# A change to a kernel

A Trainium2 kernel in Tile. Each change is traced through the code before it is run; then its result is given, and at the end why.

## The inputs

From the reference program:

~~~python
D_MODEL = 1024
BATCH = 1
SEQ = 512
DEPTH = 1
EPS = 1e-6
A_GROUPS = 8
A_GROUP_DIM = D_MODEL // A_GROUPS
A_WIDTH = A_GROUPS * A_GROUP_DIM
CHUNK = 128
B_HEADS = 8
B_HEAD_DIM = D_MODEL // 16
B_V_DIM = 2 * B_HEAD_DIM
QK_WIDTH = B_HEADS * 2 * B_HEAD_DIM
B_WIDTH = B_HEADS * B_V_DIM
Q_BLOCK = 128
IN_COLS = 2 * A_WIDTH + 2 * QK_WIDTH + B_WIDTH
N_GROUPS = 4
EXPERTS_PER_GROUP = 8
N_EXPERTS = N_GROUPS * EXPERTS_PER_GROUP
TOP_K = 2
D_EXPERT = D_MODEL // 4
MOE_BLOCK = 128
CHUNK_2 = 64
SB_BLOCK = 128
DN_HEADS = 4
DN_DK = 128
DN_DV = 128
DN_CONV = 4
SB_HEADS = 8
SB_DH = 64
DN_WIDTH = DN_HEADS * DN_DV
SB_WIDTH = SB_HEADS * SB_DH
N_BRANCH = 2
A_QKV1 = 2 * DN_HEADS * DN_DK + DN_WIDTH
A_Z1 = A_QKV1 + DN_WIDTH
A_B1 = A_Z1 + DN_HEADS
A_A1 = A_B1 + DN_HEADS
B_QKV1 = A_A1 + 3 * SB_WIDTH
B_Z1 = B_QKV1 + SB_WIDTH
G1 = B_Z1 + N_BRANCH * D_MODEL
PROJ_WIDTH = G1
_drawn_inputs = setup_inputs
def setup_inputs(seed=0):
    out = dict(first_inputs(seed))
    for name, value in second_inputs(seed + 1).items():
        if name != "x":
            out[name + "_2"] = value
    return out
def setup_inputs(seed=0):
    import zlib
    import numpy as np
    out = dict(_drawn_inputs(seed))
    spreads = {}
    factors = {'v_norm_g': 3.841,
     'b_s': 3.051,
     'q_norm_g': 4.395,
     'k_norm_g': 2.943,
     'lambda_k1': 5.281,
     'lambda_q2': 5.657,
     'sub_norm_g': 4.047,
     'b_gate': 3.865,
     'b_rg': 6.009,
     'b_re': 4.889,
     'norm_gain_2': 5.877,
     'b_gate_2': 8.0,
     'dn_out_gain_2': 8.0,
     'sb_q_gain_2': 8.0,
     'sb_k_gain_2': 8.0}
    for name, (base, spread) in spreads.items():
        noise = np.random.default_rng([zlib.crc32(name.encode()), seed]).standard_normal(out[name].shape)
        drawn = base * np.exp(spread * noise) if base else spread * noise
        out[name] = __import__('jax').numpy.asarray(drawn.astype(out[name].dtype))
    for name, factor in factors.items():
        out[name] = (out[name] * factor).astype(out[name].dtype)
    return out
~~~

## The kernel

This version passes the check below. Parts that the changes do not touch are left out, as marked.

~~~python
import math
from contextlib import ExitStack, contextmanager, nullcontext
import concourse.bass as bass
import concourse.tile as tile
from concourse import mybir
from concourse._compat import with_exitstack
from concourse.masks import make_identity
F = mybir.dt.float32
R = mybir.dt.float32r
I32 = mybir.dt.int32
BF = mybir.dt.bfloat16
AF = mybir.ActivationFunctionType
OP = mybir.AluOpType
AX = mybir.AxisListType
PSUM = bass.MemoryType.PSUM
P = 128
# ... lines 17 to 23 left out
    K.tc.cur_priority = value
    yield
    K.tc.cur_priority = old
def rsqrt_newton(K, out, src, scale, n, tag, eng=None):
# ... lines 28 to 32 left out
    nc.vector.tensor_scalar(v, src, scale, EPS, op0=OP.mult, op1=OP.add)
    ti = t.bitcast(I32)
    nc.vector.tensor_scalar(ti, v.bitcast(I32), 1, None, op0=OP.logical_shift_right)
    nc.vector.tensor_scalar(y.bitcast(I32), ti, -1.0, float(0x5F3759DF), op0=OP.mult, op1=OP.add)
    for it in range(3):
        eng.tensor_mul(t, y, y)
        eng.tensor_mul(t, t, v)
        eng.tensor_scalar(t, t, -0.5, 1.5, op0=OP.mult, op1=OP.add)
        eng.tensor_mul(out if it == 2 else y, t, y)
def split_scaled(K, H, L, src, gain):
    K.nc.scalar.activation(H, src, AF.Copy, scale=gain)
    K.nc.vector.scalar_tensor_tensor(L, src, gain, H.bitcast(F), op0=OP.mult, op1=OP.subtract)
def split_plain(K, H, L, src):
    K.nc.scalar.copy(H, src)
    return K.nc.vector.tensor_sub(L, src, H.bitcast(F))
def load_w(K, W, n0, width, nk, name, hook=None):
    parts = []
    for q in range(0, nk, 4):
        raw = K.wp.tile([P, 4, width], F, name=f"raw_{name}_{q}", tag="raw", bufs=K.nraw)
        K.nc.sync.dma_start(raw, W[q * P:(q + 4) * P, n0:n0 + width].rearrange("(c p) n -> p c n", p=P))
# ... lines 53 to 56 left out
def dense(K, xs, W, n0, nk, evac, name, stationary="x", width=512, hook=None):
    nc = K.nc
    raws = load_w(K, W, n0, width, nk, name, hook)
    acc = [K.psd.tile([P, 512], F, name=f"acc_{name}_{t}", tag="acc") for t in range(4)]
    for k in range(0, nk, 2):
        wH = K.wp.tile([P, 2, width], R, name=f"wH_{name}_{k}", tag="wH", bufs=K.nwh)
        wL = K.wp.tile([P, 2, width], R, name=f"wL_{name}_{k}", tag="wL", bufs=K.nwh)
        split_plain(K, wH, wL, raws[k // 4][:, k % 4:k % 4 + 2])
        for kk in range(2):
            d = k + kk
            H, L = xs(d)
            for t in range(4):
                ts = slice(t * P, t * P + P)
                s, e = d == 0, d == nk - 1
                if stationary == "x":
                    nc.tensor.matmul(acc[t][:, :width], H[:, ts], wH[:, kk], start=s, stop=False)
                    nc.tensor.matmul(acc[t][:, :width], H[:, ts], wL[:, kk], start=False, stop=False)
                    nc.tensor.matmul(acc[t][:, :width], L[:, ts], wH[:, kk], start=False, stop=e)
                else:
                    nc.tensor.matmul(acc[t], wH[:, kk, ts], H, start=s, stop=False)
                    nc.tensor.matmul(acc[t], wH[:, kk, ts], L, start=False, stop=False)
                    nc.tensor.matmul(acc[t], wL[:, kk, ts], H, start=False, stop=e)
    for t in range(4):
        evac(t, acc[t])
def transpose_x(K, x, rcol, gcol, hs, name):
    nc = K.nc
    src = [K.t8.tile([P, 4, 512], F, name=f"xn_{name}{n}", tag="t8") for n in range(2)]
# ... lines 84 to 86 left out
    for d in range(8):
# ... lines 88 to 90 left out
        H, L = hs(d)
        split_scaled(K, H, L, ps, gcol[:, d:d + 1])
def row_rms(K, src, out, name):
    nc = K.nc
    ss = K.sm.tile([P, 4, 2], F, name=f"ss_{name}", tag="ss")
    for t in range(4):
        for half in range(2):
            junk = K.sp.tile([P, 512], F, name=f"junk_{name}_{half}_{t}", tag="junk", bufs=2)
            nc.scalar.activation(junk, src[half][:, t], AF.Square, accum_out=ss[:, t, half:half + 1])
# ... lines 100 to 112 left out
        K.c_off[key] = (cols, off)
# ... lines 114 to 117 left out
def consts_early(K, I):
    K.ident = K.cp.tile([P, P], F, name="ident")
    make_identity(K.nc, K.ident)
    K.c_off = {}
# ... lines 122 to 124 left out
    K.cc = colf
    const_cols(K, I, "a", [("g1", I["norm1_g"][0].rearrange("(c p) -> c p", p=P))], K.nc.scalar)
def consts(K, I):
# ... lines 128 to 130 left out
    const_cols(K, I, "b", [
        ("gq", I["q_norm_g"]), ("gk", I["k_norm_g"]), ("gsub", I["sub_norm_g"]), ("gv", I["v_norm_g"][0]),
        ("bg", seg("b_gate")), ("g2", seg("norm2_g")), ("g3", seg("norm_gain_2")), ("bg2", seg("b_gate_2")),
        ("gdn", I["dn_out_gain_2"]), ("cw", I["conv_w_2"][0].rearrange("k (c p) -> (k c) p", p=P)),
        ("gsq", I["sb_q_gain_2"]), ("gsk", I["sb_k_gain_2"])], nc.sync)
    for key, n, f in (("gq", 1, 0.125), ("gsq", 1, 0.125), ("gsub", 1, 0.8), ("gdn", 1, 0.5), ("bg", 16, 0.5),
                      ("bg2", 16, 0.5)):
        nc.vector.tensor_scalar_mul(K.cc(key, 0, n), K.cc(key, 0, n), f)
def alibi(K):
    nc = K.nc
    base_i = K.sp.tile([P, 512], I32, name="base_i", tag="junk", bufs=2)
# ... lines 142 to 147 left out
def neg_lambda(K, I):
    nc = K.nc
    lamv = K.sp.tile([P, 4, 64], F, name="lamv", tag="junk", bufs=2)
    for j, nm in enumerate(("lambda_q1", "lambda_k1", "lambda_q2", "lambda_k2")):
# ... lines 152 to 155 left out
    nc.vector.tensor_reduce(ls, lp, axis=AX.X, op=OP.add)
    nc.scalar.activation(ls, ls, AF.Exp)
    nlam = K.sm.tile([P, 1], F, name="nlam")
    nc.vector.scalar_tensor_tensor(nlam, ls[:, 1:2], -0.2, ls[:, 0:1], op0=OP.add, op1=OP.subtract)
    return nlam
def first_attention(K, I, hs, filler):
# ... lines 162 to 164 left out
    def load_half(hh):
        tok = {}
        ssq = {}
        for nm, n0 in (("q", 2048), ("k", 3072)):
            T = K.t8.tile([P, 4, 512], F, name=f"{nm}tok{hh}", tag="t8")
            ss = K.sm.tile([P, 4, 8], F, name=f"ss{nm}{hh}")
            def ev(t, acc, T=T, ss=ss, nm=nm):
                nc.scalar.copy(T[:, t], acc)
                junk = K.sp.tile([P, 512], F, name=f"jk{nm}{hh}{t}", tag="junk", bufs=2)
                nc.scalar.activation(junk, acc, AF.Square)
                nc.vector.tensor_reduce(ss[:, t], junk.rearrange("p (g d) -> p g d", d=64), axis=AX.X, op=OP.add)
            dense(K, hs, w_in, n0 + 512 * hh, 8, ev, f"{nm}{hh}")
# ... lines 177 to 185 left out
        V = K.t8.tile([P, 4, 512], F, name=f"vtok{hh}", tag="t8")
        def evv(t, acc):
            if t % 2:
                nc.scalar.copy(V[:, t], acc)
            else:
                nc.vector.tensor_copy(V[:, t], acc)
        dense(K, hs, w_in, 4096 + 512 * hh, 8, evv, f"v{hh}")
        return tok["q"], tok["k"], V
    def scores(hh, j, Q, Kt):
# ... lines 195 to 197 left out
        for i, (src, g) in enumerate(((Q, "gq"), (Kt, "gk"))):
# ... lines 199 to 201 left out
            split_scaled(K, qk[:, 2 * i], qk[:, 2 * i + 1], ps, K.cc(g))
        bias = K.sp.tile([P, 512], F, name=f"bias{h}", tag="bias", bufs=2)
        nc.vector.tensor_scalar_mul(bias, base, 2.0 ** -(h + 1))
# ... lines 205 to 208 left out
        for b in range(4):
            Ln = P * (b + 1)
            for c in range(2):
# ... lines 212 to 214 left out
                nc.tensor.matmul(ps[:, :Ln], qk[rs, 0, bs], qk[rs, 2, :Ln], start=True, stop=False)
                nc.tensor.matmul(ps[:, :Ln], qk[rs, 0, bs], qk[rs, 3, :Ln], start=False, stop=False)
                nc.tensor.matmul(ps[:, :Ln], qk[rs, 1, bs], qk[rs, 2, :Ln], start=False, stop=True)
                nc.vector.tensor_tensor_reduce(
                    out=s[:, c, offs[b]:offs[b] + Ln], in0=ps[:, :Ln], in1=bias[:, 512 - Ln:],
                    op0=OP.add, op1=OP.max, scale=1.0, scalar=-3.0e38, accum_out=mx[:, b, c:c + 1])
        nc.vector.tensor_scalar_mul(mx, mx, -1.0)
        for b in range(4):
            for c in range(2):
                sl = s[:, c, offs[b]:offs[b] + P * (b + 1)]
                nc.scalar.activation(sl, sl, AF.Exp, bias=mx[:, b, c:c + 1], accum_out=sums[:, c, b:b + 1])
# ... lines 226 to 228 left out
        nc.vector.scalar_tensor_tensor(coef, sums[:, 0], K.nlam, rec[:, 1], op0=OP.mult, op1=OP.mult)
        return h, cs, s, rec, coef, offs
    def mix(st, V, O):
        h, cs, s, rec, coef, offs = st
        pso = K.psb.tile([P, 4, P], F, name=f"pso{h}", tag="ob", bufs=1)
        for b in range(4):
            sl = slice(offs[b], offs[b] + P * (b + 1))
            nc.vector.scalar_tensor_tensor(s[:, 0, sl], s[:, 1, sl], coef[:, b:b + 1], s[:, 0, sl],
                                           op0=OP.mult, op1=OP.add)
# ... lines 238 to 241 left out
            if b % 2:
                nc.scalar.copy(aT[:, :b + 1], pst[:, :b + 1])
# ... lines 244 to 248 left out
    def finish(hh, O):
        ss = K.sm.tile([P, 4, 4], F, name=f"sso{hh}")
        for t in range(4):
            junk = K.sp.tile([P, 512], F, name=f"jo{hh}{t}", tag="jo", bufs=1)
            nc.scalar.activation(junk, O[:, t], AF.Square)
            nc.vector.tensor_reduce(ss[:, t], junk.rearrange("p (g d) -> p g d", d=P), axis=AX.X, op=OP.add)
# ... lines 255 to 259 left out
    def yb_half(hh, O):
        H = K.t8.tile([P, 4, 512], R, name=f"ybH{hh}", tag="t8")
        L = K.t8.tile([P, 4, 512], R, name=f"ybL{hh}", tag="t8")
        for j in range(4):
# ... lines 264 to 266 left out
            split_scaled(K, H[:, j], L[:, j], ps, K.cc("gsub"))
        return H, L
    halves = []
    tok = load_half(0)
    for hh in range(2):
# ... lines 272 to 274 left out
        if True:
            O = K.t8.tile([P, 4, 512], F, name=f"otok{hh}", tag="t8")
# ... lines 277 to 284 left out
        K.tc.cur_priority = p0 + 20000
        tok = nxt
    return halves, nxt
def gate_values(K, I, hs):
    nc = K.nc
    Vs = []
    for n in range(2):
        V = K.t8.tile([P, 4, 512], F, name=f"va{n}", tag="t8")
        ss = K.sm.tile([P, 4, 4], F, name=f"ssva{n}")
        def ev(t, acc):
            nc.scalar.copy(V[:, t], acc)
            junk = K.sp.tile([P, 512], F, name=f"jva{n}{t}", tag="junk", bufs=2)
            nc.scalar.activation(junk, acc, AF.Square)
            nc.vector.tensor_reduce(ss[:, t], junk.rearrange("p (g d) -> p g d", d=P), axis=AX.X, op=OP.add)
        dense(K, hs, I["w_in"][0], 1024 + 512 * n, 8, ev, f"va{n}")
# ... lines 300 to 306 left out
def gating(K, I, hs, Vs):
# ... lines 308 to 312 left out
    for q in range(2):
# ... lines 314 to 316 left out
        nc.scalar.copy(wsT[:, 4 * q:4 * q + 4], ps)
# ... lines 318 to 320 left out
    for n in range(2):
        z = K.sp.tile([P, 4, 512], F, name=f"z{n}", tag="s", bufs=2)
        for gg in range(4):
# ... lines 324 to 327 left out
            nc.vector.scalar_tensor_tensor(
                z[:, gg].rearrange("p (t s) -> p t s", s=P), ps, K.cc("gv", g),
                wb[:, 1, g:g + 1].to_broadcast((P, 4, P)), op0=OP.mult, op1=OP.add)
        H = K.t8.tile([P, 4, 512], R, name=f"yaH{n}", tag="t8")
        L = K.t8.tile([P, 4, 512], R, name=f"yaL{n}", tag="t8")
        def evu(t, acc):
            nc.vector.tensor_mul(z[:, t], acc, z[:, t])
            split_plain(K, H[:, t], L[:, t], z[:, t])
        dense(K, hs, I["w_in"][0], 512 * n, 8, evu, f"u{n}", stationary="w")
        ya.append((H, L))
    return ya
def gate_unit(K, hs, Wg, g0, bkey, n, br, pool, tag):
    nc = K.nc
    g = pool.tile([P, 4, 512], F, name=f"g_{bkey}{br}{n}", tag=tag)
    def evg(t, acc):
        with after(K):
            nc.scalar.activation(g[:, t], acc, AF.Tanh, bias=K.cc(bkey, 8 * br + 4 * n + t), scale=0.5)
        nc.vector.tensor_scalar(g[:, t], g[:, t], 0.5, 0.5, op0=OP.mult, op1=OP.add)
    dense(K, hs, Wg, g0 + 1024 * br + 512 * n, 8, evg, f"g{bkey}{br}{n}", stationary="w")
    return g
def up_unit(K, ys, Wu, nk, g, m, bkey, n, br):
    nc = K.nc
    def evu(t, acc):
        if br == 0:
# ... lines 352 to 355 left out
    dense(K, ys, Wu, 512 * n, nk, evu, f"up{bkey}{br}{n}", stationary="w")
def split_merged(K, ms, bkey):
    out = []
    for n in range(2):
        H = K.t8.tile([P, 4, 512], R, name=f"mH_{bkey}{n}", tag="t8")
        L = K.t8.tile([P, 4, 512], R, name=f"mL_{bkey}{n}", tag="t8")
        for t in range(0, 4, 2):
            split_plain(K, H[:, t:t + 2], L[:, t:t + 2], ms[n][:, t:t + 2])
        out.append((H, L))
# ... lines 365 to 367 left out
def first_block(K, I, dbg):
# ... lines 369 to 371 left out
    for half in range(2):
        t = K.t8.tile([P, 4, 512], F, name=f"x{half}", tag="t8")
# ... lines 374 to 377 left out
    K.alibi = alibi(K)
# ... lines 379 to 381 left out
    for half in range(2):
        h.append((K.t8.tile([P, 4, 512], R, name=f"hH{half}", tag="t8"),
                  K.t8.tile([P, 4, 512], R, name=f"hL{half}", tag="t8")))
    hs = sel(h)
    transpose_x(K, xs, r, K.cc("g1", 0, 8), hs, "h1")
    yb, Vs = first_attention(K, I, hs, lambda: gate_values(K, I, hs))
    consts2(K)
    router_consts(K)
    ya = gating(K, I, hs, Vs)
    ms = []
    for n in range(2):
        m = K.sp.tile([P, 4, 512], F, name=f"m1{n}", tag="s", bufs=2)
        for br, (ys, Wu) in enumerate(((ya, "w_up_a"), (yb, "w_up_b"))):
            g = gate_unit(K, hs, I["w_gate"][0], 0, "bg", n, br, K.t8r, "t8r")
            up_unit(K, sel(ys), I[Wu][0], 8, g, m, "bg", n, br)
# ... lines 397 to 399 left out
def out_and_logits(K, I, m, xr):
# ... lines 401 to 404 left out
    nc.vector.tensor_mul(wr, wr, bcast3(K.cc("g2", 0, 8), 36))
    K.br = K.cp.tile([P, 36], F, name="br")
    nc.scalar.dma_start(K.br[:, 0:4], I["b_rg"].to_broadcast((P, 4)))
    nc.scalar.dma_start(K.br[:, 4:36], I["b_re"].to_broadcast((P, 32)))
    gg = K.t8r.tile([P, 2, 1024], F, name="g2b", tag="t8r")
    K.g2b = gg[:, 0]
    nc.scalar.dma_start(K.g2b, I["norm2_g"].to_broadcast((P, 1024)))
    G2 = K.t8r.tile([P, 2, 1024], F, name="G2", tag="t8r")
    K.Gs = [G2[:, 0], G2[:, 1], gg[:, 1]]
    for G in K.Gs:
        nc.gpsimd.memset(G, 0.0)
    K.h2d = K.dp.tile([512, 1024], F, name="x1d")
    K.ss2 = K.sm.tile([P, 4, 2], F, name="ss_n2")
    K.pre = {}
    def prefetch(e):
        K.pre[e] = moe_weights(K, I, e)
    x1, K.lgh = [], []
    for n in range(2):
        xo = K.t8.tile([P, 4, 512], F, name=f"x1_{n}", tag="t8")
        nc.gpsimd.dma_start(xo, xr[:, :, 512 * n:512 * n + 512])
        if m is not None:
            def ev(t, acc):
                nc.vector.tensor_add(xo[:, t], acc, xo[:, t])
            dense(K, sel(m), I["w_out"][0], 512 * n, 8, ev, f"o1{n}", hook=lambda: prefetch(0) if n else None)
# ... lines 429 to 433 left out
        for d in range(4):
# ... lines 435 to 437 left out
            if d % 2:
                nc.scalar.copy(xT[:, d], ps)
            else:
                nc.vector.tensor_copy(xT[:, d], ps)
        for t in range(4):
            junk = K.sp.tile([P, 512], F, name=f"jn2{n}{t}", tag="jo", bufs=1)
            nc.scalar.activation(junk, xo[:, t], AF.Square, accum_out=K.ss2[:, t, n:n + 1])
# ... lines 445 to 459 left out
        K.lgh = lgh
# ... lines 461 to 463 left out
def router_consts(K):
    nc, V = K.nc, K.nc.vector
    it = K.sp.tile([P, 2, P], I32, name="it", tag="junk", bufs=2)
# ... lines 467 to 469 left out
    K.slot = K.cp.tile([P, P], F, name="slot")
    V.tensor_copy(K.slot, it[:, 0])
    K.pj = K.cp.tile([P, 9], F, name="pj")
    V.tensor_copy(K.pj, it[:, 1, 0:9])
    pf = K.pj[:, 0:1]
    K.mh = K.cp.tile([P, 2], F, name="mh")
    V.tensor_scalar(K.mh[:, 0:1], pf, 64.0, None, op0=OP.is_lt)
    V.tensor_scalar(K.mh[:, 1:2], pf, 64.0, None, op0=OP.is_ge)
    K.Cb = K.cp.tile([P, 4, 16, 7], BF, name="Cb")
# ... lines 479 to 481 left out
    K.ustr = K.cp.tile([P, 2, P], BF, name="ustr")
    V.tensor_sub(K.ustr[:, 0], K.uinc, K.ident)
    V.tensor_copy(K.ustr[:, 1], K.ones)
    K.JJ = K.cp.tile([P, 64], F, name="JJ")
    V.tensor_add(K.JJ, K.ident[:, 0:64], K.ident[:, 64:128])
def router(K):
# ... lines 488 to 503 left out
    V = nc.vector
# ... lines 505 to 508 left out
    V.tensor_add(lg, lg, bc(K.br.unsqueeze(1), (4, 36)))
# ... lines 510 to 512 left out
        V.tensor_reduce(mx, src, axis=AX.X, op=OP.max)
        V.tensor_tensor(oh, src, bc(mx.unsqueeze(3), (4, g, n)), op=OP.is_equal)
        V.tensor_mul(oh, oh, bc(jf[:, :n].unsqueeze(1).unsqueeze(1), (4, g, n)))
        V.tensor_reduce(fi, oh, axis=AX.X, op=OP.min)
        V.tensor_tensor(oh, oh, bc(fi.unsqueeze(3), (4, g, n)), op=OP.is_equal)
# ... lines 518 to 523 left out
    V.scalar_tensor_tensor(le2, oh1, NEG, le, op0=OP.mult, op1=OP.add)
# ... lines 525 to 542 left out
    K.posm = K.cp.tile([P, 4, 32], F, name="posm")
    big = tmp(4, 32)
    V.tensor_scalar(big.rearrange("p t e -> p (t e)"), Mv, -1.0e6, 1.0e6, op0=OP.mult, op1=OP.add)
# ... lines 546 to 553 left out
    K.gi = K.cp.tile([P, 16], I32, name="gi")
    K.ti = K.cp.tile([P, 16], I32, name="ti")
    K.rs = K.cp.tile([P, 16], F, name="rslot")
    for k0, nk in ((0, 2), (2, 14)):
        psd = K.psb.tile([P, nk, 7], F, name=f"psdisp{k0}", tag="b", bufs=3)
# ... lines 559 to 570 left out
    K.mxi = K.cp.tile([P, 1], I32, name="mxi")
# ... lines 572 to 574 left out
    nc.scalar.activation(eg, eg, AF.Exp)
    gate = tmp(4)
    V.tensor_reduce(gate, eg, axis=AX.X, op=OP.add)
# ... lines 578 to 581 left out
    V.tensor_reduce(e2, d12, axis=AX.X, op=OP.add)
    nc.scalar.activation(e2, e2, AF.Exp)
# ... lines 584 to 586 left out
    K.cw = K.cp.tile([P, 2, 4], F, name="cw")
    V.tensor_mul(K.cw[:, 0], gate, den)
    V.tensor_mul(K.cw[:, 1], K.cw[:, 0], e2)
def slot_index(K, sb, gi, ti, rs, nk, nm):
    V = K.nc.vector
    f = K.sm.tile([P, 2, nk], F, name=f"sidx{nm}")
    V.scalar_tensor_tensor(f[:, 0], sb[:, :, 1], 128.0, sb[:, :, 0], op0=OP.mult, op1=OP.add)
    V.tensor_scalar(f[:, 0], f[:, 0], 1.0, 4096.0, op0=OP.mult, op1=OP.add)
# ... lines 595 to 597 left out
    V.tensor_scalar(f[:, 1], sb[:, :, 2], K.mh[:, 0:1], None, op0=OP.mult)
    V.scalar_tensor_tensor(f[:, 1], sb[:, :, 3], K.mh[:, 1:2], f[:, 1], op0=OP.mult, op1=OP.add)
    V.scalar_tensor_tensor(f[:, 1], f[:, 0], 2.0, f[:, 1], op0=OP.mult, op1=OP.add)
    V.tensor_copy(ti, f[:, 1])
def moe_weights(K, I, e, dyn=False):
# ... lines 603 to 606 left out
        nm = "d"
# ... lines 608 to 610 left out
        nm = str(e)
    w13 = []
    for q in range(2):
        t = K.t8.tile([P, 4, 512], F, name=f"w13_{nm}_{q}", tag="t8")
# ... lines 615 to 619 left out
        w2 = K.wp.tile([P, 2, 1024], F, name=f"w2_{nm}", tag="raw", bufs=K.nraw)
    else:
        w2 = K.t8.tile([P, 2, 1024], F, name=f"w2_{nm}", tag="t8")
# ... lines 623 to 625 left out
    K.nc.gpsimd.indirect_dma_start(out=G, out_offset=None, in_=K.h2d[:, :],
                                   in_offset=bass.IndirectOffsetOnAxis(ap=idx, axis=0),
                                   bounds_check=511, oob_is_err=False)
def scatter_rows(K, Y, idx):
    K.nc.gpsimd.indirect_dma_start(out=K.yd[:, :], out_offset=bass.IndirectOffsetOnAxis(ap=idx, axis=0),
                                   in_=Y, in_offset=None, bounds_check=1023, oob_is_err=False)
def pack_rows(K, G, rs, nm):
    nc = K.nc
    nc.vector.scalar_tensor_tensor(G, G, rs, K.g2b, op0=OP.mult, op1=OP.mult)
    S = K.sp.tile([P, 8, 2, 2, 64], R, name=f"S{nm}", tag="s", bufs=2)
    for q in range(2):
# ... lines 637 to 639 left out
        H, L = S[:, 4 * q:4 * q + 4, :, 0], S[:, 4 * q:4 * q + 4, :, 1]
        nc.scalar.copy(H, ps)
        nc.vector.tensor_sub(L, ps, H.bitcast(F))
    return S
def expert_in(K, S, js, w13, nm, mid=None):
    nc = K.nc
    acc = [K.psd.tile([P, 512], F, name=f"acc_e{nm}{j}", tag="acc") for j in js]
    for k in range(0, 8, 2):
        wH = K.wp.tile([P, 2, 512], R, name=f"ewH{nm}_{k}", tag="wH", bufs=K.nwh)
        wL = K.wp.tile([P, 2, 512], R, name=f"ewL{nm}_{k}", tag="wL", bufs=K.nwh)
        spl = split_plain(K, wH, wL, w13[k // 4][:, k % 4:k % 4 + 2])
# ... lines 651 to 656 left out
        K.last_in = mm
        if mid is not None and k == 2:
            with K.tc.issue_after(spl.ins), K.tc.issue_after(mm.ins):
                mid()
    out = []
    for a, j in zip(acc, js):
        pre = K.sp.tile([P, 512], F, name=f"pre{nm}{j}", tag="bias", bufs=2)
        nc.scalar.copy(pre, a)
# ... lines 665 to 667 left out
        th = K.sp.tile([P, 2, 64], F, name=f"th{nm}{j}", tag="th", bufs=2)
        nc.scalar.activation(th, pm[:, 0:2], AF.Tanh, scale=0.5)
        hid = K.sp.tile([P, 2, 64], F, name=f"hid{nm}{j}", tag="hid", bufs=2)
        nc.vector.scalar_tensor_tensor(th, th, 1.0, pm[:, 0:2], op0=OP.add, op1=OP.mult)
        nc.vector.scalar_tensor_tensor(hid, th, 0.5, pm[:, 2:4], op0=OP.mult, op1=OP.mult)
        out.append(hid)
    return out
def expert_out(K, po, j, hid, w2):
    for n in range(2):
        for f in range(2):
            K.nc.tensor.matmul(po[n][64 * j:64 * j + 64], hid[:, f], w2[:, f, 512 * n:512 * n + 512],
                               start=(f == 0), stop=(f == 1), tile_position=(0, 64 * j))
def moe(K, I, x1):
# ... lines 681 to 685 left out
    K.yd = K.dp.tile([1024, 1024], F, name="yd")
    def finish(po, Y, idx):
        nc.scalar.copy(Y[:, 0:512], po[0])
        nc.vector.tensor_copy(Y[:, 512:1024], po[1])
        scatter_rows(K, Y, idx)
    def out_tiles(nm):
        po = [K.psd.tile([P, 512], F, name=f"po{nm}_{n}", tag="acc") for n in range(2)]
        Y = K.sp.tile([P, 1024], F, name=f"Y{nm}", tag="aT", bufs=2)
        return po, Y
# ... lines 695 to 702 left out
    for k in range(16):
# ... lines 704 to 710 left out
        po, Y = out_tiles(str(k))
        with tc.issue_after(K.last_in.ins) if k == 15 else nullcontext():
            for j in range(2):
                expert_out(K, po, j, hid[j], ws[j])
        finish(po, Y, K.ti[:, k:k + 1])
    x2 = []
    for n in range(2):
        xo = K.t8.tile([P, 4, 512], F, name=f"x2_{n}", tag="t8")
# ... lines 719 to 722 left out
    for t in range(4):
        y = K.t8.tile([P, 2, 1024], F, name=f"yl{t}", tag="t8")
        nc.sync.dma_start(y, yv[t])
        for n in range(2):
            for i in range(2):
                nc.vector.scalar_tensor_tensor(x2[n][:, t], y[:, i, 512 * n:512 * n + 512], K.cw[:, i, t:t + 1],
                                               x2[n][:, t], op0=OP.mult, op1=OP.add)
    return x2
def overflow(K, I, G, out_tiles, finish):
# ... lines 732 to 738 left out
    with tc.If(rv > 64):
# ... lines 740 to 742 left out
        with tc.For_i(0, 4) as r:
            with tc.For_i(0, 32) as e:
                pe = K.sp.tile([P, 4, 2], F, name="pe", tag="ovp", bufs=1)
                nc.sync.dma_start(pe, pd[bass.ds(e, 1)].rearrange("o p t i -> (o p) t i"))
                nc.vector.tensor_scalar(pe[:, :, 0], pe[:, :, 0], roff, None, op0=OP.add)
# ... lines 748 to 765 left out
                S = pack_rows(K, G, rs, "ov")
                w13, w2 = moe_weights(K, I, e, dyn=True)
                hid = expert_in(K, S, [0, 1], w13, "ov")
                po, Y = out_tiles("ov")
                for j in range(2):
                    expert_out(K, po, j, hid[j], w2)
                finish(po, Y, ti)
            nc.vector.tensor_scalar(roff, roff, -128.0, None, op0=OP.add)
def consts2(K):
    nc = K.nc
    c = K.cp
    K.ones = c.tile([P, P], F, name="ones")
    nc.gpsimd.memset(K.ones, 1.0)
    K.uinc = c.tile([P, P], F, name="uinc")
    nc.gpsimd.affine_select(out=K.uinc, in_=K.ones, pattern=[[1, P]], base=0, channel_multiplier=-1,
                            compare_op=OP.is_ge, fill=0.0)
    up = K.sp.tile([P, P], F, name="upper", tag="junk", bufs=2)
    nc.vector.tensor_sub(up, K.uinc, K.ident)
    K.lmask = c.tile([P, 8, P], F, name="lmask")
# ... lines 785 to 788 left out
    xf = K.sp.tile([P, P], F, name="xf", tag="bias", bufs=2)
    nc.vector.tensor_copy(xf, xi[:, 0])
    for lb in range(7):
        nc.vector.scalar_tensor_tensor(K.lmask[:, lb], xf, float(2 ** lb), up, op0=OP.is_ge, op1=OP.mult)
# ... lines 793 to 797 left out
    K.ntri = c.tile([P, 2, P], R, name="ntri")
    low = K.sp.tile([P, 2, P], F, name="low", tag="junk", bufs=2)
    nc.vector.tensor_scalar(low[:, 0], K.uinc, 1.0, -1.0, op0=OP.mult, op1=OP.add)
    nc.vector.tensor_scalar(low[:, 1], K.ones, -1.0, None, op0=OP.mult)
# ... lines 802 to 804 left out
def delta_inputs(K, I, hs, W):
# ... lines 806 to 808 left out
    for ti, nm in enumerate(("k", "q", "v")):
# ... lines 810 to 812 left out
        T = K.t8.tile([P, 4, 512], F, name=f"tok2{nm}", tag="t8")
        def ev(h, acc, nm=nm, U=U, T=T, col0=col0, ti=ti):
            j0 = col0 // P + h
            y = K.sp.tile([P, 512], F, name=f"cv{nm}{h}", tag="cv", bufs=2)
            th = K.sp.tile([P, 512], F, name=f"cth{nm}{h}", tag="cth", bufs=2)
            nc.scalar.activation(y, acc, AF.Copy, scale=K.cc("cw", 36 + j0))
            nc.vector.tensor_copy(U[:, h, 3:515], acc)
            for j in range(3):
                nc.vector.scalar_tensor_tensor(y, U[:, h, j:j + 512], K.cc("cw", 12 * j + j0), y, op0=OP.mult, op1=OP.add)
            nc.scalar.activation(th, y, AF.Tanh, scale=0.5)
            nc.vector.scalar_tensor_tensor(y, th, 1.0, y, op0=OP.add, op1=OP.mult)
# ... lines 824 to 827 left out
            if nm == "v":
                nc.scalar.activation(dst, ps, AF.Copy, scale=0.5)
            else:
                nc.scalar.copy(dst, ps)
                nc.scalar.activation(th.rearrange("p (t d) -> p t d", d=P), ps, AF.Square)
                nc.vector.tensor_reduce(ss[:, ti, :, h], th.rearrange("p (t d) -> p t d", d=P), axis=AX.X, op=OP.add)
        dense(K, hs, W, col0, 8, ev, f"a{nm}", stationary="w")
# ... lines 835 to 840 left out
def delta_gates(K, I, BA):
# ... lines 842 to 846 left out
    nc.scalar.activation(beta, BA[:, :, 0:4], AF.Tanh, scale=0.5)
    nc.vector.tensor_scalar(beta, beta, 0.5, 0.5, op0=OP.mult, op1=OP.add)
    nc.scalar.activation(al[:, 0], al[:, 0], AF.Exp)
# ... lines 850 to 853 left out
    nc.scalar.activation(l, l, AF.Exp, scale=-1.0)
    nc.scalar.activation(l, l, AF.Ln, bias=1.0)
    g = K.sm.tile([P, 4, 4], F, name="gdel")
    nc.vector.scalar_tensor_tensor(g, a, 0.0, l, op0=OP.max, op1=OP.add)
    nc.vector.scalar_tensor_tensor(g, g, -1.0, al[:, 0:1].to_broadcast((P, 4, 4)), op0=OP.mult, op1=OP.mult)
# ... lines 859 to 867 left out
    nc.scalar.activation(ex, ex, AF.Exp)
    be = K.sm.tile([P, 16], F, name="bexp")
    nc.vector.tensor_mul(be, beta.rearrange("p t h -> p (t h)"), ex[:, 0])
    return beta.rearrange("p t h -> p (t h)"), g, gc, ex, be
def delta_prep(K, t, tok, r, dg, qT, kqT):
    nc = K.nc
    beta, g, gc, ex, be = dg
# ... lines 875 to 882 left out
    for src, dst in ((kn, kT), (qn, qT[:, t])):
# ... lines 884 to 886 left out
        nc.scalar.copy(dst, ps)
    kbe = K.sp.tile([P, 4, P], F, name=f"kbe{t}", tag="kbe", bufs=2)
# ... lines 889 to 897 left out
    nc.scalar.activation(DL, DL, AF.Exp, scale=-1.0)
    nc.scalar.activation(DU, DU, AF.Exp)
# ... lines 900 to 911 left out
    for h in range(4):
        nc.scalar.activation(X[:, h], pk[:, h], AF.Copy, scale=beta[:, 4 * t + h:4 * t + h + 1])
# ... lines 914 to 918 left out
    nc.scalar.copy(MT, pm)
# ... lines 920 to 927 left out
def delta_level(K, st, lb):
# ... lines 929 to 935 left out
    nc.scalar.copy(X, px)
# ... lines 937 to 943 left out
        nc.vector.tensor_sub(T, T, p2)
    nc.vector.tensor_sub(Tt, Tt, p1)
def delta_apply(K, st, wT):
    nc = K.nc
    t = st["t"]
    Tt, vn, kbe = st["W5"][:, 2], st["vn"], st["kbe"]
    pu = K.psb.tile([P, 4, P], F, name=f"psu{t}", tag="b", bufs=3)
    for h in range(4):
        nc.tensor.matmul(pu[:, h], Tt[:, h], vn[:, h], start=True, stop=True)
    nc.scalar.copy(vn, pu)
    pw = K.psb.tile([P, 4, P], F, name=f"psw{t}", tag="b", bufs=3)
    for h in range(4):
        nc.tensor.matmul(pw[:, h], kbe[:, h], Tt[:, h], start=True, stop=True)
    nc.scalar.copy(wT[:, t], pw)
    nc.vector.tensor_mul(st["kn"], st["kn"], bcast3(st["ekd"], P))
def delta_scan(K, tok, dg, qT, wT, kqT, O):
    nc = K.nc
    ex = dg[3]
    S = None
    for t in range(4):
        u = tok["v"][:, t].rearrange("p (h d) -> p h d", d=P)
        kd = tok["k"][:, t].rearrange("p (h d) -> p h d", d=P)
        Ot = O[:, t].rearrange("p (h d) -> p h d", d=P)
        if t:
            pw = K.psb.tile([P, 4, P], F, name=f"psws{t}", tag="b", bufs=3)
            for h in range(4):
                nc.tensor.matmul(pw[:, h], wT[:, t, h], S[:, h], start=True, stop=True)
            nc.vector.tensor_sub(u, u, pw)
            pq = K.psb.tile([P, 4, P], F, name=f"psqs{t}", tag="b", bufs=3)
            for h in range(4):
                nc.tensor.matmul(pq[:, h], qT[:, t, h], S[:, h], start=True, stop=True)
            for h in range(4):
                nc.scalar.activation(Ot[:, h], pq[:, h], AF.Copy, scale=ex[:, 0, 4 * t + h:4 * t + h + 1])
        po = K.psb.tile([P, 4, P], F, name=f"pso2{t}", tag="b", bufs=3)
        for h in range(4):
            nc.tensor.matmul(po[:, h], kqT[:, t, h], u[:, h], start=True, stop=True)
        if t:
            nc.vector.tensor_add(Ot, Ot, po)
        else:
            nc.scalar.copy(Ot, po)
        if t < 3:
            pS = K.psb.tile([P, 4, P], F, name=f"psS{t}", tag="b", bufs=3)
            for h in range(4):
                nc.tensor.matmul(pS[:, h], kd[:, h], u[:, h], start=True, stop=True)
            Sn = K.sp.tile([P, 4, P], F, name=f"S2{t}", tag="kT", bufs=2)
            if t:
                for h in range(4):
                    nc.vector.scalar_tensor_tensor(Sn[:, h], S[:, h], ex[:, 1, 4 * t + h:4 * t + h + 1], pS[:, h],
                                                   op0=OP.mult, op1=OP.add)
            else:
                nc.vector.tensor_copy(Sn, pS)
            S = Sn
def after(K):
    return K.tc.issue_after(K.act_mark.ins) if K.act_mark is not None else nullcontext()
OFFS = [0, 512, 896, 1152]
def stick_qk(K, c2, Q, Kt):
    nc = K.nc
    qk = K.t8r.tile([P, 4, 512], R, name=f"qkbT{c2}", tag="t8r")
    for i, (src, gk) in enumerate(((Q, "gsq"), (Kt, "gsk"))):
        ps = K.psb.tile([P, 512], F, name=f"psqkb{c2}_{i}", tag="b", bufs=3)
        for t in range(4):
            nc.tensor.transpose(ps[:, t * P:t * P + P], src[:, t, c2 * P:c2 * P + P], K.ident)
        split_scaled(K, qk[:, 2 * i], qk[:, 2 * i + 1], ps, K.cc(gk))
    return qk
def stick_keep(K, h, qk):
    nc = K.nc
    hh = h % 2
    rs = slice(64 * hh, 64 * hh + 64)
    HL = K.sp.tile([P, 2, 1280], R, name=f"spHL{h}", tag="s", bufs=2)
    LS = K.sp.tile([P, 1280], F, name=f"LS{h}", tag="kbe", bufs=2)
    for kb in range(4):
        n = 512 - P * kb
        o = slice(OFFS[kb], OFFS[kb] + n)
        ks, qs = slice(kb * P, kb * P + P), slice(kb * P, 512)
        pz = K.psb.tile([P, 512], F, name=f"psz{h}_{kb}", tag="b", bufs=3)
        z = pz[:, :n]
        nc.tensor.matmul(z, qk[rs, 2, ks], qk[rs, 0, qs], start=True, stop=False)
        nc.tensor.matmul(z, qk[rs, 2, ks], qk[rs, 1, qs], start=False, stop=False)
        nc.tensor.matmul(z, qk[rs, 3, ks], qk[rs, 0, qs], start=False, stop=True)
        l = K.sp.tile([P, 512], F, name=f"l{h}_{kb}", tag=("cv", "junk")[kb % 2], bufs=2)[:, :n]
# ... lines 1024 to 1034 stand in the diff
                                compare_op=OP.is_gt, fill=0.0)
        split_plain(K, HL[:, 0, o], HL[:, 1, o], sp)
    return HL, LS
def stick_mix(K, h, st, po, V):
    nc = K.nc
    HL, LS = st
    hh = h % 2
    for kb in range(4):
        n = 512 - P * kb
        o = slice(OFFS[kb], OFFS[kb] + n)
        pr = K.psb.tile([P, 512], F, name=f"psr{h}_{kb}", tag="b", bufs=3)
        for i in range(2):
            nc.tensor.matmul(pr[:, :n], K.ntri[:, 0], HL[:, i, o], start=(i == 0), stop=(i == 1 and kb == 3))
        for k2 in range(kb + 1, 4):
            n2 = 512 - P * k2
            for i in range(2):
# ... lines 1051 to 1063 stand in the diff
        cur = st
        if h < 7:
            c = (h + 1) // 2
            if c not in qks:
                qks[c] = stick_qk(K, c, Q, Kt)
            st = stick_keep(K, h + 1, qks[c])
        if h % 2 == 0:
# ... lines 1071 to 1077 stand in the diff
    r3 = K.sm.tile([P, 4], F, name="r3")
    row_rms(K, x2, r3, "n3")
    for n in range(2):
        nc.sync.dma_start(x2d.rearrange("(t p) d -> p t d", p=P)[:, :, 512 * n:512 * n + 512], x2[n])
    h = []
    for half in range(2):
        h.append((K.t8.tile([P, 4, 512], R, name=f"h3H{half}", tag="t8"),
                  K.t8.tile([P, 4, 512], R, name=f"h3L{half}", tag="t8")))
    hs = sel(h)
    transpose_x(K, x2, r3, K.cc("g3", 0, 8), hs, "h3")
    tok, r = delta_inputs(K, I, hs, W)
    BA = K.sm.tile([P, 4, 8], F, name="BA")
    bt = {}
    ssb = K.sm.tile([P, 2, 4, 8], F, name="ssb")
    def sq(i, t, src):
        junk = K.sp.tile([P, 512], F, name=f"jb{i}{t}", tag="junk", bufs=2)
        nc.scalar.activation(junk, src, AF.Square)
        nc.vector.tensor_reduce(ssb[:, i, t], junk.rearrange("p (g d) -> p g d", d=64), axis=AX.X, op=OP.add)
    Q = K.t8.tile([P, 4, 512], F, name="qbtok", tag="t8")
    def evA(t, acc):
        nc.vector.tensor_copy(BA[:, t], acc[:, 0:8])
        nc.scalar.copy(Q[:, t, 0:252], acc[:, 8:260])
    def evB(t, acc):
        nc.scalar.copy(Q[:, t, 252:512], acc[:, 0:260])
        sq(0, t, Q[:, t])
    dense(K, hs, W, 2048, 8, evA, "qbA", width=260)
    dg = delta_gates(K, I, BA)
    dense(K, hs, W, 2308, 8, evB, "qbB", width=260)
    qT = K.t8.tile([P, 4, 4, P], F, name="qT2", tag="t8")
    wT, kqT = (K.t8r.tile([P, 4, 4, P], F, name=nm, tag="t8r") for nm in ("wT2", "kqT2"))
    p0 = K.tc.cur_priority
    K.tc.cur_priority = p0 + 10000
    Kt = K.t8.tile([P, 4, 512], F, name="kbtok", tag="t8")
    def evK(t, acc):
        nc.scalar.copy(Kt[:, t], acc)
        sq(1, t, acc)
    dense(K, hs, W, 2568, 8, evK, "kb")
    V = K.t8.tile([P, 4, 512], F, name="vbtok", tag="t8")
    dense(K, hs, W, 3080, 8, lambda t, acc: nc.scalar.copy(V[:, t], acc), "vb")
    rb = K.sm.tile([P, 2, 32], F, name="rb2")
    rsqrt_newton(K, rb.rearrange("p a b -> p (a b)"), ssb.rearrange("p a t h -> p (a t h)"), 1.0 / 64, 64, "b2")
    for i, T in enumerate((Q, Kt)):
        for t in range(4):
            v = T[:, t].rearrange("p (g d) -> p g d", d=64)
            nc.vector.tensor_mul(v, v, bcast3(rb[:, i, 8 * t:8 * t + 8], 64))
    def raw_unit(n0, nm):
        Z = K.t8.tile([P, 4, 512], F, name=nm, tag="t8")
        def ev(t, acc):
            if t % 2:
                nc.scalar.copy(Z[:, t], acc)
            else:
# ... lines 1129 to 1140 stand in the diff
            for lb in range(1, 7):
                for st in a:
                    delta_level(K, st, lb)
            for st in a:
                delta_apply(K, st, wT)
        O = tok["q"]
        delta_scan(K, tok, dg, qT, wT, kqT, O)
        sso = K.sm.tile([P, 16], F, name="sso2")
        for t in range(4):
            junk = K.sp.tile([P, 512], F, name=f"jo2{t}", tag="kT", bufs=2)
            nc.scalar.activation(junk, O[:, t], AF.Square)
            nc.vector.tensor_reduce(sso[:, 4 * t:4 * t + 4], junk.rearrange("p (g d) -> p g d", d=P), axis=AX.X, op=OP.add)
        ro = K.sm.tile([P, 16], F, name="ro2")
        rsqrt_newton(K, ro, sso, 1.0 / P, 16, "o2")
        for t in range(4):
            v = O[:, t].rearrange("p (g d) -> p g d", d=P)
            nc.vector.tensor_mul(v, v, bcast3(ro[:, 4 * t:4 * t + 4], P))
        for hd in range(4):
            ps = K.psb.tile([P, 512], F, name=f"psoa{hd}", tag="b", bufs=3)
# ... lines 1160 to 1200 stand in the diff
    out = []
    for n in range(2):
        xo = K.t8.tile([P, 4, 512], F, name=f"xo{n}", tag="t8")
        nc.gpsimd.dma_start(xo, x2d.rearrange("(t p) d -> p t d", p=P)[:, :, 512 * n:512 * n + 512])
        def ev(t, acc):
            nc.vector.tensor_add(xo[:, t], acc, xo[:, t])
        dense(K, sel(m), I["w_out_2"][0], 512 * n, 8, ev, f"o2{n}")
        out.append(xo)
    return out
@with_exitstack
def body(ctx: ExitStack, tc, I, O, dbg=None):
    K = Ctx()
    K.tc, K.nc = tc, tc.nc
    nc = tc.nc
    K.nraw, K.nwh = 2, 2
    K.act_mark = None
    K.cp = ctx.enter_context(tc.tile_pool(name="cp", bufs=1))
    K.wp = ctx.enter_context(tc.tile_pool(name="wp", bufs=2))
    K.t8 = ctx.enter_context(tc.tile_pool(name="t8", bufs=12))
    K.t8r = ctx.enter_context(tc.tile_pool(name="t8r", bufs=2))
    K.psd = ctx.enter_context(tc.tile_pool(name="psd", bufs=4, space=PSUM))
    K.psb = ctx.enter_context(tc.tile_pool(name="psb", bufs=3, space=PSUM))
    K.dp = ctx.enter_context(tc.tile_pool(name="dp", bufs=1, space=bass.MemoryType.DRAM))
    def tok(ap):
        return ap.rearrange("(t p) d -> p t d", p=P)
    def load(name):
        xs = []
        for n in range(2):
            xo = K.t8.tile([P, 4, 512], F, name=f"ld{n}", tag="t8")
            nc.sync.dma_start(xo, tok(I[name])[:, :, 512 * n:512 * n + 512])
            xs.append(xo)
        return xs
    def store(dst, x):
        for n in range(2):
            nc.sync.dma_start(tok(dst)[:, :, 512 * n:512 * n + 512], x[n])
    with ExitStack() as s1:
        K.sm = s1.enter_context(tc.tile_pool(name="sm", bufs=1))
        K.sp = s1.enter_context(tc.tile_pool(name="sp", bufs=2))
        if dbg in ("x2", "b2"):
            consts_early(K, I)
            consts(K, I)
            consts2(K)
            router_consts(K)
            x = load("xin") if dbg == "b2" else out_and_logits(K, I, None, tok(I["xin"]))
        else:
            x = first_block(K, I, dbg)
        if dbg not in ("x1", "b2"):
            x = moe(K, I, x)
    if dbg in ("x1", "x2"):
        store(O, x)
        return
    K.sm = ctx.enter_context(tc.tile_pool(name="sm2", bufs=1))
    K.sp = ctx.enter_context(tc.tile_pool(name="sp2", bufs=2))
    x2d = K.dp.tile([512, 1024], F, name="x2d")
    x = second_block(K, I, x, x2d)
    store(O, x)
_INS = ["x", "norm1_g", "w_in", "v_norm_g", "w_s", "b_s", "q_norm_g", "k_norm_g", "lambda_q1", "lambda_k1",
        "lambda_q2", "lambda_k2", "sub_norm_g", "w_up_a", "w_up_b", "w_gate", "b_gate", "w_out", "norm2_g",
        "w_rg", "b_rg", "w_re", "b_re", "w1", "w3", "w2", "norm_gain_2", "w_in_2", "b_gate_2", "conv_w_2",
        "a_log_2", "dt_bias_2", "dn_out_gain_2", "sb_q_gain_2", "sb_k_gain_2", "w_up_a_2", "w_up_b_2", "w_out_2"]
def kernel(**inputs):
    import numpy as np
    import concourse.bacc as bacc
    from concourse.bass_utils import run_bass_kernel_spmd
    nc = bacc.Bacc("TRN2", target_bir_lowering=False, num_devices=1)
    arrays, aps = {}, {}
    for name in _INS:
        a = np.ascontiguousarray(inputs[name])
        arrays[f"in_{name}"] = a
        aps[name] = nc.dram_tensor(f"in_{name}", a.shape, mybir.dt.from_np(a.dtype), kind="ExternalInput").ap()
    out = nc.dram_tensor("out_0", (1, 512, 1024), F, kind="ExternalOutput").ap()
    with tile.TileContext(nc) as tc:
        body(tc, aps, out[0])
    r = run_bass_kernel_spmd(nc, [arrays], core_ids=[0])
    return np.asarray(r.results[0]["out_0"]).reshape(1, 512, 1024)
~~~

## The check

Each version is built for the chip and then run in the instruction-level simulator with its race detector on. The run must end, and the outputs must be finite and agree with the reference within bounds. A version can fail by a data race, a semaphore race, a deadlock, NaN or inf, wrong values, a read of memory that it has not written, or a refusal by the build. The simulator fills memory that was never written with NaN and refuses most reads of bytes that still belong to an earlier tile. Tile gives a tile its slot at its first write; tiles of one tag take their slots in the order in which the code first writes them, while other ready work may be reordered; a deadlock over slots is found when the kernel is built.

## Change 1, to the kernel above

~~~diff
--- before.py
+++ after.py
@@ -1024,11 +1024,11 @@
         sp = K.sp.tile([P, 512], F, name=f"sp{h}_{kb}", tag=("cth", "kT")[kb % 2], bufs=2)[:, :n]
         ab = nc.scalar.activation(l, z, AF.Abs)
         if h == 0 and kb == 0:
-            with K.tc.issue_after(ab.ins):
+            with K.tc.issue_after(ab.ins), K.tc.issue_after(K.tanh_last.ins):
                 K.act_mark = nc.scalar.preload_act_table_set("natural_log_exp_and_others")
         with after(K):
             nc.scalar.activation(l, l, AF.Exp, scale=-1.0)
-        nc.scalar.activation(l, l, AF.Ln, bias=1.0)
+        K.ln_last = nc.scalar.activation(l, l, AF.Ln, bias=1.0)
         nc.vector.scalar_tensor_tensor(sp, z, 0.0, l, op0=OP.max, op1=OP.add)
         nc.vector.scalar_tensor_tensor(LS[:, o], z, 0.0, l, op0=OP.min, op1=OP.subtract)
         nc.gpsimd.affine_select(out=sp[:, :P], in_=sp[:, :P], pattern=[[1, P]], base=0, channel_multiplier=-1,
@@ -1051,13 +1051,13 @@
                 nc.tensor.matmul(pr[:, n - n2:n], K.ntri[:, 1], HL[:, i, OFFS[k2]:OFFS[k2] + n2],
                                  start=False, stop=(k2 == 3 and i == 1))
         nc.vector.tensor_add(LS[:, o], LS[:, o], pr[:, :n])
-        K.act_last = nc.scalar.activation(LS[:, o], LS[:, o], AF.Exp)
+        nc.scalar.activation(LS[:, o], LS[:, o], AF.Exp)
         dg = LS[:, OFFS[kb]:OFFS[kb] + P]
         nc.gpsimd.affine_select(out=dg, in_=dg, pattern=[[1, P]], base=0, channel_multiplier=-1,
                                 compare_op=OP.is_gt, fill=0.0)
         nc.tensor.matmul(po[64 * hh:64 * hh + 64, P * kb:512], V[:, kb, h * 64:h * 64 + 64], LS[:, o],
                          start=(kb == 0), stop=(kb == 3), tile_position=(0, 64 * hh))
-def stick(K, Q, Kt, V, ob):
+def stick(K, Q, Kt, V, zb):
     qks = {0: stick_qk(K, 0, Q, Kt)}
     st = stick_keep(K, 0, qks[0])
     for h in range(8):
@@ -1071,7 +1071,7 @@
             po = K.psb.tile([P, 512], F, name=f"psob{h}", tag="ob", bufs=1)
         stick_mix(K, h, cur, po, V)
         if h % 2:
-            K.nc.scalar.copy(ob[:, h // 2], po)
+            K.nc.vector.scalar_tensor_tensor(zb[:, h // 2], po, 0.5, zb[:, h // 2], op0=OP.mult, op1=OP.mult)
 def second_block(K, I, x2, x2d):
     nc = K.nc
     W = I["w_in_2"][0]
@@ -1129,12 +1129,15 @@
                 nc.vector.tensor_copy(Z[:, t], acc)
         dense(K, hs, W, n0, 8, ev, nm, stationary="w")
         return Z
-    za = K.t8.tile([P, 4, 512], F, name="za", tag="t8")
-    def evz(t, acc):
-        th = K.sp.tile([P, 512], F, name=f"tha{t}", tag="junk", bufs=2)
-        nc.scalar.activation(th, acc, AF.Tanh, scale=0.5)
-        nc.vector.scalar_tensor_tensor(za[:, t], th, 1.0, acc, op0=OP.add, op1=OP.mult)
-    dense(K, hs, W, 1536, 8, evz, "za", stationary="w")
+    def silu2_unit(n0, nm):
+        z = K.t8.tile([P, 4, 512], F, name=nm, tag="t8")
+        def evz(t, acc):
+            th = K.sp.tile([P, 512], F, name=f"t{nm}{t}", tag="junk", bufs=2)
+            K.tanh_last = nc.scalar.activation(th, acc, AF.Tanh, scale=0.5)
+            nc.vector.scalar_tensor_tensor(z[:, t], th, 1.0, acc, op0=OP.add, op1=OP.mult)
+        dense(K, hs, W, n0, 8, evz, nm, stationary="w")
+        return z
+    za = silu2_unit(1536, "za")
     with prio(K, p0):
         for t in range(0, 4, 2):
             a = [delta_prep(K, u, tok, r, dg, qT, kqT) for u in (t, t + 1)]
@@ -1160,41 +1163,30 @@
             for t in range(4):
                 nc.tensor.transpose(ps[:, t * P:t * P + P], O[:, t, hd * P:hd * P + P], K.ident)
             nc.vector.scalar_tensor_tensor(za[:, hd], ps, K.cc("gdn"), za[:, hd], op0=OP.mult, op1=OP.mult)
+    zb = silu2_unit(3592, "zb")
     K.tc.cur_priority = p0 + 20000
     with prio(K, p0 + 30000):
-        zb = raw_unit(3592, "zb")
-        gates = {(0, br): raw_unit(4104 + 1024 * br, f"gr{br}") for br in range(2)}
-    ob = K.t8.tile([P, 4, 512], F, name="ob", tag="t8")
-    stick(K, Q, Kt, V, ob)
+        gates = {(n, br): raw_unit(4104 + 1024 * br + 512 * n, f"gr{n}{br}") for n, br in ((0, 0), (0, 1), (1, 0))}
+    stick(K, Q, Kt, V, zb)
     K.tc.cur_priority = p0 + 40000
-    K.act_mark = K.act_last
-    def silu2(z, t):
-        th = K.sp.tile([P, 512], F, name=f"thz{t}", tag="junk", bufs=2)
-        with after(K):
-            nc.scalar.activation(th, z[:, t], AF.Tanh, scale=0.5)
-        nc.vector.scalar_tensor_tensor(z[:, t], th, 1.0, z[:, t], op0=OP.add, op1=OP.mult)
-    for c2 in range(4):
-        silu2(zb, c2)
-        nc.vector.scalar_tensor_tensor(zb[:, c2], ob[:, c2], 0.5, zb[:, c2], op0=OP.mult, op1=OP.mult)
-    for br in range(2):
-        g = gates[0, br]
+    K.act_mark = K.ln_last
+    for (n, br), g in gates.items():
         for t in range(4):
             with after(K):
-                nc.scalar.activation(g[:, t], g[:, t], AF.Tanh, bias=K.cc("bg2", 8 * br + t), scale=0.5)
+                nc.scalar.activation(g[:, t], g[:, t], AF.Tanh, bias=K.cc("bg2", 8 * br + 4 * n + t), scale=0.5)
             nc.vector.tensor_scalar(g[:, t], g[:, t], 0.5, 0.5, op0=OP.mult, op1=OP.add)
+    gates[1, 1] = gate_unit(K, hs, W, 4104, "bg2", 1, 1, K.t8, "t8")
     ys = []
     for nm, z in (("oa", za), ("ob", zb)):
         H = K.t8.tile([P, 4, 512], R, name=f"{nm}H", tag="t8")
         L = K.t8.tile([P, 4, 512], R, name=f"{nm}L", tag="t8")
-        for t in range(0, 4, 2):
-            split_plain(K, H[:, t:t + 2], L[:, t:t + 2], z[:, t:t + 2])
+        for t in range(4):
+            split_plain(K, H[:, t], L[:, t], z[:, t])
         ys.append((H, L))
     ms = []
     for n in range(2):
         m = K.sp.tile([P, 4, 512], F, name=f"m2{n}", tag="s", bufs=2)
         for br in range(2):
-            if (n, br) not in gates:
-                gates[n, br] = gate_unit(K, hs, W, 4104, "bg2", n, br, K.t8, "t8")
             up_unit(K, sel([ys[br]]), I[("w_up_a_2", "w_up_b_2")[br]][0], 4, gates[n, br], m, "bg2", n, br)
         ms.append(m)
     m = split_merged(K, ms, "bg2")
~~~

### Trace

1. The hunks, in order.
 - `stick_keep`: the `preload_act_table_set` gets a second issue edge, to `K.tanh_last`. The Ln result is kept as `K.ln_last`.
 - `stick_mix`: the last Exp is no longer stored.
 - `stick`: takes `zb`. The ScalarE copy of `po` (tag "ob") into `ob` becomes a VectorE product into `zb`.
 - `silu2_unit` replaces the inline `za` code and also makes `zb`; tags "t8" and "junk".
 - Tail: the `ob` tile goes. The raw gates are now (0,0), (0,1), (1,0). The mark becomes `ln_last`, `gates[1,1]` comes from `gate_unit` in t8, and the split is per `t`.

2. New names. `K.tanh_last` is written inside `evz`, which `dense` calls for t = 0..3. `zb = silu2_unit(3592, "zb")` is traced before `stick(...)`, so at h=0, kb=0 the name holds the Tanh of zb, t=3. `K.ln_last` is rewritten per (h, kb). The last `stick_keep` is for h=7 (called at h=6, guard `h < 7`), kb=3, and `K.act_mark = K.ln_last` follows `stick`. The old mark was also an activation result used through `.ins`, so the type fits.

3. Does the added edge close a cycle? The preload must follow Abs(h0,kb0) and Tanh(zb,3).
 - Tanh(zb,3) needs an "acc" bank, raw, wH and wL slots, a "junk" slot and the t8 slot of zb.
 - "junk" users before it are the `jb` tiles and the za `th` tiles. Those of `stick` (`l`, kb odd) come after it in code.
 - The four acc tiles of zb follow those of za. `stick` writes no "acc" tile.
 - Abs(h0,kb0) writes a "cv" tile, not junk.
 - The marked Exps are created only from `stick_keep` on, since `K.act_mark = None` in `body` and no printed line sets it sooner. The Exps of `delta_gates` and `delta_prep` therefore carry no such edge.
 All needs of Tanh(zb,3) lie earlier in code than `stick`, so the graph stays acyclic.

4. Can `psz` banks be held against zb? A `psz` tile of tag "b" (3 slots) stays live until `scalar_tensor_tensor(LS[:, o], z, ...)`, which follows Ln, the marked Exp, the preload and finally Tanh(zb,3). The tiles of tag "b" in the delta chain and in `psoa` are written earlier in that tag's order, and the zb matmuls use `psd`. Nothing upstream of zb waits for a "b" slot behind `psz`.

5. t8 slots, 12 of them. Through za: h3H/h3L pairs 4, tok2 k,q,v 3 (7), qbtok 8, qT2 9, kbtok 10, vbtok 11, za 12. The `x2` and `xn` tiles are done after `transpose_x` and the store. Whether the left-out `U` of `delta_inputs` is in t8 is not printed, but its readers finish in that function.
 - zb is the 13th. It needs a release: tok k, tok v and qT end in `delta_scan`, traced before zb. These three serve zb, gr00 and gr01.
 - gr10 takes the slot of O = tok["q"], whose last readers are the `psoa` transposes, also traced before. Live now: h 4, Q, Kt, V, za, zb, three gates = 12.
 - Does `stick` need a t8 slot? Its tiles carry tags t8r, s, kbe, cv, junk, cth, kT, b and ob. No.

6. The next t8 tile is `g` of `gates[1,1]`, first written by Tanh t=0 under the `ln_last` edge. Q's last reader is `stick_qk(K, 3, ...)`, run at h=5, c=(5+1)//2=3. That does not depend on the gate. Kt is released there too, and V after `stick_mix` of h=7. oaH and oaL take Kt and V, or h slots once the gate matmuls end. obH and obL take h slots; `gate_unit` is the last user of `hs`. Live peak then: za, zb, 4 gates, 4 halves = 10. The merged halves need 4 after ys and the gates are read: room remains.

7. While `gates[1,1]` waits for Ln(h7,kb3), it holds four acc banks. Does anything before that Ln need them? The Ln depends, among others, on `psz`, `qk`, its "junk" slot and the "s" and "kbe" slots freed by `stick_mix`, none in `psd` or `wp`, and through the preload on Tanh(zb,3), whose acc, raw, wH and wL slots come before those of `gates[1,1]` in code order. The three raw gates precede it in the acc order and evacuate without a mark; gr10 evacuates into the slot of O. No hold turns back on itself.

8. Activation tables. With the mark now at the last Ln, the tail Exps of `stick_mix` may interleave with the gate Tanhs. The Trainium skill's ScalarE page says a function missing from the active set gives garbage silently, but that the back end places a load before every activation that needs one. `preload_act_table_set` does not remove those: Tanh, Exp and Ln already alternate in the passing code's delta part with no preload. Extra loads cost time, not values.

9. `zb` data. Product by `evz`: (tanh(z/2)+1)*z, in [channel, token] layout from stationary "w", column block 3592..4103. In `stick`, odd h gives `zb[:, h//2] = 0.5*po*zb`; h=1 writes block 0, h=7 block 3. Formerly `ob` held the same `po` and the identical product followed. Values agree. Who orders the evz write before this product? Both are VectorE accesses to the tile `zb`, which Tile tracks for read after write, and it supplies the semaphores.

10. Operands. `zb` product: in0 `po` PSUM, in1 and output SBUF: one PSUM tensor. `evz`: th in SBUF, acc in PSUM, the same count. `po` is one 2 KiB bank; its "ob" slot (bufs=1) is now released by VectorE instead of ScalarE, before the next even h writes it. That VectorE read waits on zb, made upstream of `stick`, so it can finish.

11. Gate indices. Raw starts are 4104, 5128 and 4616; `gate_unit` reads 4104+1024+512 = 5640 to 6151, and `PROJ_WIDTH` is 6152. Biases: `8*br+4*n+t` in both paths, up to 15, within the 16 "bg2" columns, pre-scaled by 0.5. (n, br) keys match the reads `gates[n, br]`. The dict is extended only after its loop ends.

12. Splits. `H[:, t]` for t=0..3 covers what the two-wide slices covered; the fp32r outputs still come from the same helpers. In `sel([ys[br]])` with nk=4 every block is written. Tile names such as `tza0`, `tzb0`, `gr10` and `g_bg211` are distinct.

13. Weighing: no fault appears on the printed lines. The riskiest new access is the edge from the preload to `K.tanh_last` together with the t8 slot of zb. It is closed by `zb = silu2_unit(3592, "zb")` standing after `delta_scan` and before `stick`, with all its slots released upstream. The version is expected to pass; remaining doubt lies in left-out lines and in table load placement.

Verdict before the run: it passes the check (chance of passing: 88 in 100).

### Result

The version passed the check.

## Why change 1 passed

A near version deadlocked:

~~~text
DeadlockException: Deadlock detected!
Tile kbe2_8908 (needed by I-8909, InstTensorTensor from kernel.py::889) is waiting for a slot of tag 'kbe' of pool 'sp2' (bufs=2); all of that tag's slots are held by kbe0_8548, kbe1_8607.
Tile qT2_7974 (needed by I-8547, InstTensorCopy from kernel.py::887) is waiting for a slot of tag 't8' of pool 't8' (bufs=12); all of that tag's slots are held by h3H0_7023, h3H1_7025, h3L0_7024, h3L1_7026, kbtok_7977, qbtok_7682, tok2k_7096, tok2q_7287, tok2v_7478, vbtok_8114, za_8266, zb_8267.
[cut]
~~~

From that version to this one:

~~~diff
--- before.py
+++ after.py
@@ -1130,6 +1130,6 @@
         dense(K, hs, W, n0, 8, ev, nm, stationary="w")
         return Z
-    za, zb = (K.t8.tile([P, 4, 512], F, name=nm, tag="t8") for nm in ("za", "zb"))
-    for z, n0, nm in ((za, 1536, "za"), (zb, 3592, "zb")):
+    def silu2_unit(n0, nm):
+        z = K.t8.tile([P, 4, 512], F, name=nm, tag="t8")
         def evz(t, acc):
             th = K.sp.tile([P, 512], F, name=f"t{nm}{t}", tag="junk", bufs=2)
@@ -1137,4 +1137,6 @@
             nc.vector.scalar_tensor_tensor(z[:, t], th, 1.0, acc, op0=OP.add, op1=OP.mult)
         dense(K, hs, W, n0, 8, evz, nm, stationary="w")
+        return z
+    za = silu2_unit(1536, "za")
     with prio(K, p0):
         for t in range(0, 4, 2):
@@ -1162,4 +1164,5 @@
                 nc.tensor.transpose(ps[:, t * P:t * P + P], O[:, t, hd * P:hd * P + P], K.ident)
             nc.vector.scalar_tensor_tensor(za[:, hd], ps, K.cc("gdn"), za[:, hd], op0=OP.mult, op1=OP.mult)
+    zb = silu2_unit(3592, "zb")
     K.tc.cur_priority = p0 + 20000
     with prio(K, p0 + 30000):
~~~

The easiest place to break was the `t8` pool, with 12 slots. Tile gives a slot at the first write, and one tag's tiles are first written in code order.

In this version the first writes up to `za` take 11 slots: four `h3` tiles, three `tok2` tiles, `qbtok`, `kbtok`, `vbtok` and `za`. `qT2`, declared earlier but first written in `delta_prep`, takes the twelfth. `zb = silu2_unit(3592, "zb")` stands after `delta_scan`. It can therefore wait for `tok2k`, `tok2v` or `qT2`, whose last readers need nothing from `zb`.

The near version ran both `dense` calls in `for z, n0, nm in ((za, 1536, "za"), (zb, 3592, "zb")):` before `delta_prep`. Its message lists exactly those 11 plus `zb_8267`, with `qT2_7974` waiting at I-8547. The three `tok2` tiles are read by `delta_scan`, which needs `qT2`. Q, Kt, V and `zb` wait for `stick`, whose `LS` tiles queue behind the delta chain's on tag `kbe`. The `h3` tiles wait for the later gate units. `kbe2_8908` waiting on `kbe0_8548` and `kbe1_8607` is likely a consequence of the same stall.

The deciding rule comes from the check's statement on slots, and the message confirms the full tag.

The trace in hindsight. Step 5, with step 13, decided it: `zb` is the thirteenth claim on `t8` and its release lies upstream in `delta_scan`.

Step 5 is false in its order, "qT2 9, kbtok 10, vbtok 11, za 12". By first write the order is kbtok 9, vbtok 10, za 11, qT2 12, since `qT2` is first written in `delta_prep`. The total of 12 stands, but the false order hides why `zb` before `delta_prep` is fatal.

Step 3 lists the earlier users of tag `junk` as the `jb` and `za` tiles only. `row_rms(K, x2, r3, "n3")` writes that tag of the same pool too, but its tiles also come before `zb`, so the conclusion holds.

Step 5 left open whether `U` sits in `t8`; the message lists no such holder at the stall. Step 8 rested on the back end placing table loads; the pass supports the values in the simulator and says nothing about load placement on a chip (not run).

To carry over. When a tile's producer moves across a long chain in a full pool, list that tag's tiles by first write, not by declaration, and check that each claim past `bufs` is freed by work that does not itself need that claim or a later one.
